# A change to a kernel

A Trainium2 kernel in raw Bass. Each change is traced through the code before it is run; then its result is given, and at the end why.

## The inputs

From the reference program:

~~~python
D_MODEL = 1024
BATCH = 1
SEQ = 512
DEPTH = 2
DEC_BATCH = 1
DEC_SEQ = 512
PAST_LEN = 128
N_META = 16
N_MIXERS = 2
N_ATTN_LAYERS = (DEPTH + 1) // 2
N_SSD_LAYERS = DEPTH // 2
EPS = 1e-6
MLA_HEADS = 16
QK_NOPE_DIM = 64
QK_ROPE_DIM = 32
QK_HEAD_DIM = QK_NOPE_DIM + QK_ROPE_DIM
V_HEAD_DIM = 64
Q_LORA_RANK = 384
KV_LORA_RANK = 256
ROPE_BASE = 10000.0
Q_BLOCK = 128
D_INNER = 2 * D_MODEL
SSD_HEAD_DIM = 64
SSD_HEADS = D_INNER // SSD_HEAD_DIM
SSD_GROUPS = 4
HEADS_PER_GROUP = SSD_HEADS // SSD_GROUPS
D_STATE = 128
D_CONV = 5
CONV_DIM = D_INNER + 2 * SSD_GROUPS * D_STATE
CHUNK = 128
META_PAD = CHUNK - N_META
FFN_HIDDEN = -(-8 * D_MODEL // (3 * 256)) * 256
kernel_name = 'hybrid_mla_ssd_encoder'
~~~

The reference program's inputs, by name, type and shape:

~~~text
x_prompt: float32 [1, 512, 1024]
x_sample: float32 [1, 512, 1024]
meta_tokens: float32 [16, 1024]
mix_norm: float32 [2, 1024]
ffn_norm: float32 [2, 1024]
mla_w_in: float32 [1, 1024, 672]
mla_q_norm: float32 [1, 384]
mla_kv_norm: float32 [1, 256]
mla_w_q_up: float32 [1, 384, 1536]
mla_w_kv_up: float32 [1, 256, 2048]
mla_q_head_norm: float32 [1, 96]
mla_k_head_norm: float32 [1, 96]
mla_w_out: float32 [1, 1024, 1024]
ssd_w_in: float32 [1, 1024, 5184]
ssd_conv_w: float32 [1, 5, 3072]
ssd_conv_b: float32 [1, 3072]
ssd_dt_bias: float32 [1, 2, 32]
ssd_a_log: float32 [1, 2, 32]
ssd_d: float32 [1, 32]
ssd_norm: float32 [1, 2048]
ssd_w_out: float32 [1, 2048, 1024]
ffn_w_gate: float32 [2, 1024, 2816]
ffn_w_up: float32 [2, 1024, 2816]
ffn_w_down: float32 [2, 2816, 1024]
final_norm: float32 [1024]
~~~

## The kernel

This version passes the check below. Parts that the changes do not touch are left out, as marked.

~~~python
import math
from contextlib import ExitStack, contextmanager
import numpy as np
import concourse.bass as bass
from concourse import mybir
F32 = mybir.dt.float32
F32R = mybir.dt.float32r
I32 = mybir.dt.int32
ALU = mybir.AluOpType
ACT = mybir.ActivationFunctionType
AX_X = mybir.AxisListType.X
AX_XY = mybir.AxisListType.XY
P = 128
D_MODEL = 1024
N_META = 16
SEQ = 512
NSEQ = 2
L = N_META + SEQ
T = NSEQ * L
# ... lines 20 to 22 left out
NB = 3
NT = T // NB
CB = NC // NB
KD = D_MODEL // P
EPS = 1e-6
HEADS, NOPE, ROPE, VD = 16, 64, 32, 64
QK = NOPE + ROPE
PAIRS = HEADS // 2
Q_RANK, KV_RANK = 384, 256
KQ, KKV = Q_RANK // P, KV_RANK // P
D_INNER, GROUPS, D_STATE, D_CONV, SHEADS, SP_ = 2048, 4, 128, 5, 32, 64
CONV_TILES = (D_INNER + 2 * GROUPS * D_STATE) // P
Z_TILES = D_INNER // P
TILES_PER_GROUP = Z_TILES // GROUPS
HPG = SHEADS // GROUPS
FFN = 2816
F_TILES = FFN // P
F_STEP = 2
F_STEPS = F_TILES // F_STEP
BLK = 8
CK = 128
CPS = SEQ // CK
WIN = NSEQ * CPS
WINS = WIN + NSEQ
HALF = 4
# ... lines 48 to 60 left out
KB = 5
KW = NSEQ * KB
# ... lines 63 to 66 left out
RING = 4
# ... lines 68 to 73 left out
U_FFN = F_TILES * 3
U_DT = 1
U_SSD_IN = CONV_TILES + Z_TILES
U_SSD_OUT = Z_TILES * KD // BLK
# ... lines 78 to 83 left out
U0_FFN1 = U0_SSD_OUT + U_SSD_OUT
# ... lines 85 to 87 left out
def unit_v(g):
    return U0_PAIR + 3 * g + 1
V_Z = U0_SSD_IN + CONV_TILES
# ... lines 91 to 96 stand in the diff
                  ("q_norm", KQ), ("kv_norm", KKV), ("q_head", 2), ("k_nope", 1), ("k_rope", 1),
                  ("conv", CONV_TILES * (D_CONV + 1)), ("skip", Z_TILES), ("ssd_norm", Z_TILES)):
# ... lines 99 to 101 left out
C_IDENT, C_PAIR, C_UPPER, C_LOWER, C_ONES, C_STRICT_LOWER, C_STRICT_UPPER, C_MASK = (P * k for k in range(8))
M_QE, M_QO, M_KE, M_KO, M_ROPE = range(5)
# ... lines 104 to 109 stand in the diff
    def _value(self, which, sem):
        n = (self.seen, self.made)[which].get(sem.name, 0)
        for i, per in self.running:
            if per[which].get(sem.name, 0):
                n = i * per[which][sem.name] + n
        return n
    def want(self, sem, k=1):
        self.seen[sem.name] = self.seen.get(sem.name, 0) + k
        return self._value(0, sem)
    def ahead(self, sem, k=1):
        return self._value(0, sem) + k
    def adds(self, sem, k=1):
        self.made[sem.name] = self.made.get(sem.name, 0) + k
        return k
    def given(self, sem):
        assert self.made.get(sem.name, 0) > 0
        return self._value(1, sem)
# ... lines 127 to 143 left out
def seqs(ap):
    return ap.rearrange("p (s n) -> p s n", s=NSEQ)
# ... lines 146 to 169 left out
PREP, STATS = prep_orders()
# ... lines 171 to 175 left out
def real(ap):
    return seqs(ap)[:, :, N_META:]
def encoder(nc, tensors):
    base = ExitStack()
    def sem(name):
        return base.enter_context(nc.semaphore(name))
    def sb(name, shape, dt=F32, stack=None):
        return (stack or base).enter_context(nc.sbuf_tensor(name, shape, dt))
    x_d, w_d, cols_d, rows_d, const_d, trig_d, out_d = (tensors[n] for n in INPUTS + ("out",))
    saved_d = nc.dram_tensor("saved", (KD, P, T), F32, kind="Internal").ap()
# ... lines 186 to 191 stand in the diff
    Whi = [sb(f"Whi{s}", [P, BLK, P], F32R) for s in range(2)]
    Wlo = [sb(f"Wlo{s}", [P, BLK, P], F32R) for s in range(2)]
    H = sb("H", [P, KD, T])
    cols = sb("cols", [P, NCOLS])
# ... lines 196 to 201 stand in the diff
    KS = sb("KS", [CW, 2, KW])
    MX, SSUM, SINV = (sb(n, [CW, RING]) for n in ("MX", "SSUM", "SINV"))
# ... lines 204 to 214 left out
    def col(name, k=0, n=1):
        return cols[:, COLS[name] + k:COLS[name] + k + n]
# ... lines 217 to 222 stand in the diff
        KR = [sb(f"KR{h}", [P, T], F32, s) for h in range(2)]
        with ExitStack() as s2:
            SSQ = [sb(f"SSQ{k}", [P, T], F32, s2) for k in range(2)]
            CF = [sb(f"CF{k}", [P, T], F32, s2) for k in range(2)]
# ... lines 227 to 231 left out
    trig_k = KR[1][:, 0:L]
    trig_q = RMS[:].rearrange("p (h l) -> p h l", h=2)
    with ExitStack() as s:
# ... lines 235 to 242 stand in the diff
        ROWS = sb("ROWS", [P, 2, 2, SHEADS], F32, s)
        SKIPR, SSY, DIAG = sb("SKIPR", [P, SHEADS], F32, s), sb("SSY", [P, WIN, GROUPS], F32, s), sb("DIAG", [P, CPS], F32, s)
# ... lines 245 to 270 left out
    with ExitStack() as s:
# ... lines 272 to 277 left out
        BCH1, CCH1 = (sb(n, [P, SEQ], F32, s) for n in ("BCH1", "CCH1"))
        GD = sb("GD", [P, CPS, CK], F32, s)
        LHS1 = sb("LHS1", [P, 2, SEQ], F32R, s)
# ... lines 281 to 286 stand in the diff
    with ExitStack() as s:
        QHI, QLO, KHI, KLO = ([sb(f"{n}{h}", [P, T], F32R, s) for h in range(2)] for n in ("QHI", "QLO", "KHI", "KLO"))
        V = [sb(f"V{k}", [CW, KW, 2, P], F32, s) for k in range(2)]
        O = [sb(f"O{k}", [CW, KW, P], F32, s) for k in range(2)]
        KFT = sb("KFT", [2 * KW, CW], F32, s)
    PS = base.enter_context(nc.psum_tensor("PS", [P, 8, 512], F32))
# ... lines 293 to 307 left out
    def wide(ap, n):
        return ap.unsqueeze(2).broadcast_to([P, ap.shape[1], n])
    def behind(i, k):
# ... lines 311 to 316 stand in the diff
    w_full = [sem(f"w_full{s}") for s in range(2)]
    w_free = [sem(f"w_free{s}") for s in range(2)]
    to_vector = [sem(f"to_vector{b}") for b in range(2)]
    to_scalar = [sem(f"to_scalar{b}") for b in range(2)]
    grp_free = [sem(f"grp_free{b}") for b in range(2)]
    vec_steps, act_steps, pool_steps = sem("vec_steps"), sem("act_steps"), sem("pool_steps")
    const_in = sem("const_in")
    x_in = [sem(f"x_in{k}") for k in range(KD)]
    h_ready = sem("h_ready")
    hi_ready, u_ready = sem("hi_ready"), sem("u_ready")
    sq_full, sq_free, sum_ready = sem("sq_full"), sem("sq_free"), sem("sum_ready")
    stat_full, row_ready = sem("stat_full"), sem("row_ready")
    rms_ready = sem("rms_ready")
    trig_in, rope_sq, rope_ready = sem("trig_in"), sem("rope_sq"), sem("rope_ready")
    prep_full, prep_taken, stats_full, stats_taken = (sem(n) for n in ("prep_full", "prep_taken", "stats_full", "stats_taken"))
    q_squared, k_squared, q_turned, kr_taken = (sem(n) for n in ("q_squared", "k_squared", "q_turned", "kr_taken"))
    ks_ready, qs_ready = sem("ks_ready"), sem("qs_ready")
    ks_out, ks_in, k_scaled = sem("ks_out"), sem("ks_in"), sem("k_scaled")
    k_hi, k_lo, q_hi, q_lo = (sem(n) for n in ("k_hi", "k_lo", "q_hi", "q_lo"))
    sc_full, nb_ready, p_full, pt_full = (sem(n) for n in ("sc_full", "nb_ready", "p_full", "pt_full"))
    pt_vector, pt_scalar, rinv_ready = sem("pt_vector"), sem("pt_scalar"), sem("rinv_ready")
    ov_full, o_evicted, w_high = sem("ov_full"), sem("o_evicted"), sem("w_high")
    o_split = sem("o_split")
    gate_ready, silu_ready, hid_ready = sem("gate_ready"), sem("silu_ready"), sem("hid_ready")
    hid_hi, hid_split = sem("hid_hi"), sem("hid_split")
    out_ready, out_done = sem("out_ready"), sem("out_done")
    yc_ready, ys_ready, xt_full, xt_taken = (sem(n) for n in ("yc_ready", "ys_ready", "xt_full", "xt_taken"))
    xt_out, bc_out = ([sem(f"{n}{k}") for k in range(2)] for n in ("xt_out", "bc_out"))
# ... lines 345 to 360 left out
    dt_turned, spread_full, spread_taken = sem("dt_turned"), sem("spread_full"), sem("spread_taken")
    ssd_rms, h_back = sem("ssd_rms"), [sem(f"h_back{k}") for k in range(HBACK)]
# ... lines 363 to 368 stand in the diff
    def _(sp):
        c = Counts()
        def load(u, s):
            sp.dma_start(Wraw[s][:], w_d[u].rearrange("p (k m) -> p k m", m=P)
                         if isinstance(u, int) else
                         w_d[bass.ds(u, 1)].rearrange("o p (k m) -> p (o k) m", m=P)).then_inc(raw_full[s], 16)
        def load_z(group, q):
            u, v = V_Z + group * TILES_PER_GROUP, V_Z + group * TILES_PER_GROUP + q
            sp.wait_ge(w_full[v % 2], c.want(w_full[v % 2]))
# ... lines 378 to 381 left out
        def load_out(n):
            v, u = V_OUT + n, U0_SSD_OUT + n // (NSEQ * CPS) * CPS + n % CPS // 2
            sp.wait_ge(w_full[v % 2], c.want(w_full[v % 2]))
            at = n % 2 * HALF * P
# ... lines 386 to 388 left out
        def load_groups(i):
            g, s, k = i // NSEQ, i % NSEQ, i % 2
            cs, at = slice(s * CPS, (s + 1) * CPS), s * L + N_META
# ... lines 392 to 456 left out
        def load_units(u0, s0, n):
            with sp.Fori(0, n // 2) as i, \
                    c.rounds(n // 2, i,
                             {w_full[0]: 1, w_full[1]: 1},
                             {}):
                for k in range(2):
                    s = (s0 + k) % 2
                    sp.wait_ge(w_full[s], c.want(w_full[s]))
                    load(i * 2 + (u0 + k), s)
            if n % 2:
                s = (s0 + n - 1) % 2
                sp.wait_ge(w_full[s], c.want(w_full[s]))
                load(u0 + n - 1, s)
        def load_last_step(u0, s0):
            for k, at in enumerate(LAST_STEP):
                s = (s0 + k) % 2
                sp.wait_ge(w_full[s], c.want(w_full[s]))
                load(u0 + at, s)
# ... lines 475 to 494 left out
        for n in range(SCAN + CPS):
            i, k = divmod(n, CPS)
            if k == 0 and i + 1 < GROUPS * NSEQ:
                if i:
                    sp.wait_ge(y_full, n)
                    sp.wait_ge(s2_ready, n)
                else:
                    sp.wait_ge(cleared, 2)
                load_groups(i + 1)
            if n + 2 < SCAN:
                sp.wait_ge(f_full, 2 * n + 2)
                load_rows(n + 2)
            if n + 1 < SCAN:
                if n:
                    sp.wait_ge(yz_done, n)
# ... lines 510 to 518 stand in the diff
        sp.wait_ge(out_done, 16 * NSEQ * KD)
    @block.gpsimd
    def _(pool):
        c = Counts()
        def split(s, loads=1):
            pool.wait_ge(raw_full[s], c.want(raw_full[s], 16 * loads))
            pool.wait_ge(w_free[s], c.want(w_free[s]))
            pool.tensor_tensor(Whi[s][:], Wraw[s][:], ones.unsqueeze(1).broadcast_to([P, BLK, P]), ALU.mult)\
                .then_inc(pool_steps, c.adds(pool_steps))
            pool.wait_ge(pool_steps, c.given(pool_steps))
            pool.tensor_tensor(Wlo[s][:], Wraw[s][:], Whi[s][:].bitcast(F32), ALU.subtract)\
                .then_inc(w_full[s], c.adds(w_full[s]))
        def split_units(u0, n):
            per = {pool_steps: 2, w_full[0]: 1, w_full[1]: 1}
            with pool.Fori(0, n // 2) as i, \
                    c.rounds(n // 2, i,
                             {raw_full[0]: 16, raw_full[1]: 16, w_free[0]: 1, w_free[1]: 1},
                             per):
                for k in range(2):
                    split((u0 + k) % 2)
            if n % 2:
                split((u0 + n - 1) % 2)
# ... lines 541 to 629 left out
        for n in range(SCAN - 2, SCAN + 3):
            c.want(raw_full[(V_OUT + n) % 2], 16)
# ... lines 632 to 638 stand in the diff
            h = real_half(H[:, k, :], 0)
            pool.tensor_tensor(h, h, real_half(RMS[:], 0), ALU.mult).then_inc(out_pool, 1)
    @block.tensor
    def _(pe):
        c = Counts()
        now = {"slot": None, "release": None}
        def mm(out, lhsT, rhs, start=True, stop=True):
            ins = pe.matmul(out, lhsT, rhs, start=start, stop=stop, skip_group_check=True)
            if now["release"] is not None:
                ins.then_inc(w_free[now["release"]], c.adds(w_free[now["release"]]))
                now["release"] = None
            return ins
        def enter_unit(u):
            s = u % 2
            pe.wait_ge(w_full[s], c.want(w_full[s]))
            now["release"], now["slot"] = now["slot"], s
        def product(out, blocks, Xhi, Xlo, kts, ready=None, inside=None):
# ... lines 656 to 666 left out
        def real_product(out, blocks, Xhi, Xlo, kts, at, ready=None, inside=None):
# ... lines 668 to 703 left out
        def sums_by_part(bank, k, src, rhs, w0=0, w1=KW):
# ... lines 705 to 734 left out
        def project(out, s, blocks, kts, i0=0, i1=None):
# ... lines 736 to 743 left out
        def project_k(p, s, bank=A_PREP):
# ... lines 745 to 750 left out
        def project_q(x, s, part, bank=A_PREP):
# ... lines 752 to 761 left out
        def project_v(g, part, bank=A_PREP):
# ... lines 763 to 922 left out
        def feed_forward(u0, b0, meta):
            b = [b0]
            def grp():
                b[0] ^= 1
                return b[0] ^ 1
# ... lines 928 to 935 left out
            def column(u, ready=None, inside=None):
                g = grp()
                enter_unit(u)
                pe.wait_ge(grp_free[g], c.want(grp_free[g]))
                times_u(g, ready, inside).then_inc(to_vector[g], c.adds(to_vector[g]))
            def half_column(bank, s, ready=None, free=None):
                for kt in range(KD):
                    if ready is not None:
                        pe.wait_ge(ready, c.want(ready))
                    for p, (W, X) in enumerate(((Whi, Uhi), (Whi, Ulo), (Wlo, Uhi))):
                        ins = mm(PS[:, bank, :], W[now["slot"]][:, kt, :], real_half(X[:, kt, :], s),
                                 start=(kt == 0 and p == 0), stop=(kt == KD - 1 and p == 2))
# ... lines 948 to 971 stand in the diff
            def after_tile(kt):
                if kt == 0:
# ... lines 974 to 978 left out
            def after_real_tile(kt):
                if kt == 2:
                    pe.wait_ge(sum_ready, c.want(sum_ready))
                    sums_by_window(2, WIN, SS).then_inc(stat_full, c.adds(stat_full))
# ... lines 983 to 992 left out
            else:
                first, second = u0 % 2, (u0 + 1) % 2
                pe.wait_ge(w_full[first], c.want(w_full[first]))
                pe.wait_ge(grp_free[0], c.want(grp_free[0]))
                now["slot"] = first
                half_column(0, 0, u_half[0])
                pe.wait_ge(w_full[second], c.want(w_full[second]))
                pe.wait_ge(grp_free[1], c.want(grp_free[1]))
# ... lines 1001 to 1003 left out
                half_column(1, 1, u_half[1]).then_inc(to_vector[0], c.adds(to_vector[0]))
                now["slot"] = second
                half_column(4, 1, None, first_free).then_inc(to_vector[1], c.adds(to_vector[1]))
                enter_unit(u0 + 2)
# ... lines 1008 to 1013 stand in the diff
                             {w_full[0]: 3, w_full[1]: 3, grp_free[0]: 6, grp_free[1]: 6, hid_split: F_STEP},
                             {w_free[0]: 3, w_free[1]: 3, to_vector[0]: 6, to_vector[1]: 6}):
                column(u0 + 2 * F_STEP)
# ... lines 1017 to 1019 left out
            at = u0 + 2 * F_STEP + per * (F_STEPS - 2)
# ... lines 1021 to 1300 left out
    def _(act):
        c = Counts()
        sq_by = [None]
        def squares(src, done, dst=SQ):
# ... lines 1305 to 1336 left out
        sq_by[0] = sum_ready
# ... lines 1338 to 1356 left out
        sq_by[0] = None
# ... lines 1358 to 1360 left out
        def take_k(p, s, bank=A_PREP):
# ... lines 1362 to 1371 left out
        def take_q(x, s, bank=A_PREP):
# ... lines 1373 to 1502 left out
        def feed_forward(n):
            def silu():
                act.wait_ge(gate_ready, c.want(gate_ready))
                act.activation(SILU[:, 0:n], GATE[:, 0:n], ACT.Silu).then_inc(silu_ready, c.adds(silu_ready))
            def split(k, hi=HIDhi):
                act.wait_ge(hid_ready, c.want(hid_ready))
                act.activation(hi[:, k, 0:n], HID[:, 0:n], ACT.Copy).then_inc(hid_hi, c.adds(hid_hi))
            for k in range(F_STEP):
                silu()
                split(k)
            with act.Fori(0, F_STEPS - 2) as i, \
                    c.rounds(F_STEPS - 2, i,
                             {gate_ready: F_STEP, hid_ready: F_STEP},
                             {silu_ready: F_STEP, hid_hi: F_STEP}):
                for k in range(F_STEP):
                    silu()
                    split(k)
            for k in range(F_STEP):
                silu()
                split(k, LASThi)
# ... lines 1523 to 1634 left out
        def high_rows(r, j):
# ... lines 1636 to 1638 left out
            act.activation(YThi[:, j, :], PS[:, turn_bank(r, j), :], ACT.Copy,
                           scale=col("ssd_norm", r // NSEQ * TILES_PER_GROUP + j)).then_inc(t_hi, 1)
# ... lines 1641 to 1690 left out
        act.wait_ge(sq_by[0], c.want(sq_by[0]))
        for k in range(KD):
            high_half(1, k)
            if k < 4:
# ... lines 1695 to 1704 stand in the diff
                act.wait_ge(sq_free, c.want(sq_free))
            square(k)
        act.wait_ge(sq_free, c.want(sq_free))
        for s in range(NSEQ):
            act.wait_ge(h_half, s + 1)
            act.activation(real_half(SQRING[1][:], s), real_half(H[:, KD - 1, :], s), ACT.Square).then_inc(sq_half, 1)
        act.wait_ge(sq_full, c.given(sq_full))
        act.wait_ge(sq_half, NSEQ)
        for k in range(DVE_TILES, KD):
            h = real_half(H[:, k, :], 0)
            act.activation(h, h, ACT.Copy, scale=col("final", k)).then_inc(h_scaled, 1)
# ... lines 1716 to 1725 left out
    def _(vec):
# ... lines 1727 to 1767 left out
        def part_sum(bank, k, n=1):
            ap = PS[0:CW, bank, k * KW:(k + n) * KW]
            return ap if n == 1 else ap.rearrange("p (k w) -> p k w", w=KW)
        def step(ins):
            ins.then_inc(vec_steps, c.adds(vec_steps))
            vec.wait_ge(vec_steps, c.given(vec_steps))
# ... lines 1774 to 1824 left out
        def take_k(p, s, bank=A_PREP):
# ... lines 1826 to 1830 left out
        def take_v(g, part, bank=A_PREP):
# ... lines 1832 to 1992 left out
        def window_factor(sums, width, w0=0):
            r, v, tmp = (RT[:, k, w0:w0 + sums.shape[1]] for k in range(3))
            step(vec.tensor_scalar(v, sums, 1.0 / width, EPS, ALU.mult, ALU.add))
            rsqrt(r, v, tmp)
# ... lines 1997 to 2015 left out
            def grp():
                b[0] ^= 1
                return b[0] ^ 1
            def parted(ap):
                return banks(ap) if meta else seqs(ap[:, 0:n])
            def add_down(m, g, final):
                vec.wait_ge(to_vector[g], c.want(to_vector[g]))
                h = banks(H[:, m, :]) if meta else real(H[:, m, :])
                ins = vec.tensor_tensor(h, h, of(g), ALU.add)
                if final:
                    ins.then_inc(vec_steps, c.adds(vec_steps))
                    vec.wait_ge(vec_steps, c.given(vec_steps))
                    vec.sem_inc(grp_free[g], 1)
                    vec.sem_inc(h_ready, 1)
                else:
                    ins.then_inc(grp_free[g], c.adds(grp_free[g]))
# ... lines 2032 to 2108 left out
        for at, n, bank, x in ((0, WIN, 7, 0), (WIN, NSEQ, 6, 2 * SHEADS)):
# ... lines 2110 to 2168 left out
        at = WINS * SHEADS
# ... lines 2170 to 2313 left out
            vec.scalar_tensor_tensor(real_half(Ulo[:, k, :], s), real_half(H[:, k, :], s), col("ffn1", k),
                                     real_half(Uhi[:, k, :], s).bitcast(F32), ALU.mult, ALU.subtract)\
# ... lines 2316 to 2397 left out
        def tail_square(k):
            vec.wait_ge(sq_full, c.want(sq_full))
            if k > 1:
                vec.wait_ge(sq_free, c.given(sq_free))
# ... lines 2402 to 2409 stand in the diff
        vec.sem_inc(row_ready, 1)
        vec.wait_ge(spread_full, c.want(spread_full, 6))
        for k in range(DVE_TILES):
            vec.scalar_tensor_tensor(real(H[:, k, :]), real(H[:, k, :]), col("final", k), PS[:, 2:6:3, :],
                                     ALU.mult, ALU.mult).then_inc(out_ready, 1)
        for k in range(DVE_TILES, KD):
            h = real_half(H[:, k, :], 1)
            vec.scalar_tensor_tensor(h, h, col("final", k), PS[:, 5, :], ALU.mult, ALU.mult).then_inc(out_ready, 1)
    base.close()
def blocks(w, kt_first=True):
# ... lines 2420 to 2515 left out
def kernel(**inputs):
# ... lines 2517 to 2530 left out
    tensors = {n: nc.dram_tensor("in_" + n, v.shape, mybir.dt.from_np(v.dtype), kind="ExternalInput").ap()
               for n, v in arrays.items()}
    tensors["out"] = nc.dram_tensor("out", (KD, P, T), F32, kind="ExternalOutput").ap()
# ... lines 2534 to 2537 left out
~~~

## The check

Each version is built for the chip and then run in the instruction-level simulator with its race detector on. The run must end, and the outputs must be finite and agree with the reference within bounds. A version can fail by a data race, a semaphore race, a deadlock, NaN or inf, wrong values, a read of memory that it has not written, or a refusal by the build. The simulator fills memory that was never written with NaN and refuses most reads of bytes that still belong to an earlier tile.

## Change 1, to the kernel above

~~~diff
--- before.py
+++ after.py
@@ -91,6 +91,34 @@
 V_OUT = V_Z + Z_TILES
 V_FFN1 = V_OUT + GROUPS * NSEQ * KD // 2
 LAST_STEP = (0, 3, 4, 5, 1, 2, 6, 7)
+KH = KD // 2
+PRODUCT_PAIRS = 2 * (F_STEPS - 1)
+SLOTS = 5
+PLAIN = 2 * F_STEP
+HG = 2 * F_STEP
+GROUPS_DOWN = -(-F_TILES // HG)
+V_DOWN = V_FFN1 + 2
+S_A = V_DOWN % 2
+BANK_A, BANK_B, BANK_C, BANK_D = (3, 4), 6, 7, 5
+def product_order():
+    order = []
+    for p in range(PRODUCT_PAIRS):
+        order.append((p, 1))
+        if p:
+            order += [(p - 1, 4), (p - 1, 3)]
+        order += [(p, k) for k in ((6, 5, 2, 7) if p == PRODUCT_PAIRS - 1 else (2, 6, 5, 7))]
+    return order + [(PRODUCT_PAIRS - 1, 4), (PRODUCT_PAIRS - 1, 3)]
+PRODUCTS = product_order()
+AT = {x: t for t, x in enumerate(PRODUCTS)}
+QUADRANT = {2: 0, 7: 3, 4: 2, 3: 1}
+TAPS = {1: (0, 0), 6: (1, 1), 7: (2, 3)}
+def pair_units(u0, p):
+    base = u0 + PLAIN + 6 * (p // 2)
+    return (base, base + 4) if p % 2 == 0 else (base + 3, base + 5)
+def step_down(u0, i):
+    return u0 + PLAIN + 6 * i + 1 if i < F_STEPS - 1 else u0 + PLAIN + 6 * i
+def taken(p, q):
+    return 4 * p + {0: 1, 3: 2, 2: 3, 1: 4}[q]
 COLS = {}
 _n = 0
 for _name, _w in (("mix0", KD), ("ffn0", KD), ("mix1", KD), ("ffn1", KD), ("final", KD),
@@ -104,6 +132,11 @@
 NCONST = C_MASK + 5
 K_R1, K_R1SQ, K_A, K_B, K_A2, K_B2, K_RR, K_V, K_TMP, K_QS, K_KF, K_BV, K_RB = 0, 1, 2, 3, 4, 5, 6, 7, 9, 11, 13, 15, 16
 INPUTS = ("x", "w", "cols", "rows", "const", "trig")
+class Again:
+    def __init__(self, sem, given):
+        self.sem, self.given = sem, given
+    def at(self, n):
+        return self.given + n
 class Counts:
     def __init__(self):
         self.seen, self.made, self.running = {}, {}, []
@@ -186,6 +219,7 @@
     bc_d = nc.dram_tensor("bc", (2 * GROUPS, P, T), F32, kind="Internal").ap()
     xt_d = nc.dram_tensor("xt", (P, WINS, (Z_TILES + GROUPS) * P), F32, kind="Internal").ap()
     z_d = nc.dram_tensor("zt", (GROUPS, WIN, P, GC), F32, kind="Internal").ap()
+    hid_d = nc.dram_tensor("hid", (F_TILES, P, NSEQ * SEQ), F32, kind="Internal").ap()
     keys_d = nc.dram_tensor("keyf", (PAIRS, 2 * KW, CW), F32, kind="Internal").ap()
     rows2_d = nc.dram_tensor("expo", (2, P, WIN * CK), F32, kind="Internal").ap()
     Wraw = [sb(f"Wraw{s}", [P, BLK, P]) for s in range(2)]
@@ -196,6 +230,8 @@
     const = sb("const", [P, NCONST])
     TOK = sb("TOK", [CW, 17, KW])
     SQ = sb("SQ", [P, T])
+    with ExitStack() as s:
+        OPS = sb("OPS", [P, 2, SEQ], F32R, s)
     SS = sb("SS", [P, T])
     RMS = sb("RMS", [P, T])
     RT = sb("RT", [P, 3, WINS])
@@ -217,6 +253,8 @@
     def tok(k, n=1):
         return TOK[:, k, :] if n == 1 else TOK[:, k:k + n, :]
     low = ExitStack()
+    with ExitStack() as s:
+        UF = [sb(f"UF{k}", [P, KD, T], F32, s) for k in range(2)]
     Uhi, Ulo = sb("Uhi", [P, KD, T], F32R, low), sb("Ulo", [P, KD, T], F32R, low)
     with ExitStack() as s:
         Chi, Clo = sb("Chi", [P, KQ + KKV, T], F32R, s), sb("Clo", [P, KQ + KKV, T], F32R, s)
@@ -235,8 +273,14 @@
         Ohi, Olo = sb("Ohi", [P, KD, T], F32R, s), sb("Olo", [P, KD, T], F32R, s)
     with ExitStack() as s:
         GATE, SILU, HID = (sb(n, [P, T], F32, s) for n in ("GATE", "SILU", "HID"))
-        HIDhi, HIDlo = sb("HIDhi", [P, F_STEP, T], F32R, s), sb("HIDlo", [P, F_STEP, T], F32R, s)
-        LASThi, LASTlo = sb("LASThi", [P, F_STEP, T], F32R, s), sb("LASTlo", [P, F_STEP, T], F32R, s)
+        with ExitStack() as s2:
+            HIDhi, HIDlo = sb("HIDhi", [P, F_STEP, T], F32R, s2), sb("HIDlo", [P, F_STEP, T], F32R, s2)
+            LASThi, LASTlo = sb("LASThi", [P, F_STEP, T], F32R, s2), sb("LASTlo", [P, F_STEP, T], F32R, s2)
+        with ExitStack() as s2:
+            T1, T2, T3 = (sb(n, [P, 2, KH, SEQ], F32R, s2) for n in ("T1", "T2", "T3"))
+        with ExitStack() as s2:
+            TF1, TF2, TF3 = (sb(n, [P, 2, KH, SEQ], F32, s2) for n in ("TF1", "TF2", "TF3"))
+            S1, S4 = (sb(n, [P, SEQ], F32, s2) for n in ("S1", "S4"))
     with ExitStack() as s:
         DT, EXPC, WST = (sb(n, [P, 2, WINS, SHEADS], F32, s) for n in ("DT", "EXPC", "WST"))
         DECAY = sb("DECAY", [P, 2, WIN, SHEADS], F32, s)
@@ -281,6 +325,18 @@
         JUNK = sb("JUNK", [P, GC], F32, s)
         G = [sb(f"G{k}", [P, CPS, CK], F32, s) for k in range(2)]
     LHS, X, BCH, CCH = [LHS0, LHS1], [X0, X1], [BCH0, BCH1], [CCH0, CCH1]
+    RAW = [Wraw[s][:, k * KH:(k + 1) * KH, :].rearrange("p k m -> p (k m)")
+           for s in (S_A, 1 - S_A) for k in range(2)]
+    R11, R12, R21, R22 = RAW
+    OPHI, OPLO = ([W[s][:, k * KH:(k + 1) * KH, :].rearrange("p k m -> p (k m)")
+                   for s in (S_A, 1 - S_A) for k in range(2)] for W in (Whi, Wlo))
+    OPHI.insert(2, OPS[:, 0])
+    OPLO.insert(2, OPS[:, 1])
+    FACTOR = {1: R11, 2: R12, 3: S4[:], 4: R22, 5: S1[:], 6: R11, 7: R21}
+    SG = [t[:, k * SEQ:(k + 1) * SEQ] for t in (GATE, SILU) for k in range(2)]
+    HQ = [t[:, k * SEQ:(k + 1) * SEQ] for t in (HID, SQ) for k in range(2)]
+    HH = [T1[:].rearrange("p a (f h) n -> p (a f) (h n)", h=NSEQ), Uhi[:, 0:HG, 0:NSEQ * SEQ]]
+    HL = [T2[:].rearrange("p a (f h) n -> p (a f) (h n)", h=NSEQ), Ulo[:, 0:HG, 0:NSEQ * SEQ]]
     SQRING, FIRST_RING = (SS, SQ, GATE, SILU), (SS, SQ, KR[0], SSQ[1])
     TA, TB = ([t[:, k * GC:(k + 1) * GC] for k in range(2)] for t in (SQ, SS))
     KX = RMS[:, 0:GC]
@@ -311,6 +367,18 @@
         return STB[:, k if i % 2 == 0 else CPS - 2 - k, :]
     def real_half(ap, s):
         return ap[:, s * L + N_META:(s + 1) * L]
+    def turned_half(ap):
+        return ap[:, 0:KH, L + N_META:2 * L]
+    def operand(k):
+        if k in (5, 6, 7):
+            t = {5: T1, 6: T2, 7: T3}[k]
+            return t[:, 0], t[:, 1]
+        if k == 4:
+            return turned_half(Uhi), turned_half(Ulo)
+        k0, s = {1: (0, 0), 2: (KH, 0), 3: (KH, 1)}[k]
+        return tuple(ap[:, k0:k0 + KH, s * L + N_META:(s + 1) * L] for ap in (Uhi, Ulo))
+    def bank_of(p, k):
+        return {2: BANK_B, 5: BANK_C, 3: BANK_C}.get(k, BANK_A[p % 2])
     def real_group(b):
         return PS[:, NB * b:NB * b + NSEQ, 0:SEQ]
     raw_full = [sem(f"raw_full{s}") for s in range(2)]
@@ -363,6 +431,16 @@
     first_free = sem("first_free")
     tail_half, h_half, sq_half, h_scaled = (sem(n) for n in ("tail_half", "h_half", "sq_half", "h_scaled"))
     factors_in, out_pool, tail_spread = sem("factors_in"), sem("out_pool"), sem("tail_spread")
+    prod_done, tapped = Again(sc_full, HEADS * KW), Again(nb_ready, HEADS * KW)
+    quad_taken, quad_silu = Again(p_full, HEADS * KW), Again(pt_vector, HEADS * KW)
+    sum_made, high_made, low_made = (Again(x, HEADS * KW) for x in (pt_scalar, rinv_ready, ov_full))
+    quarter_in, quad_out = ([Again(x, 2 * 16) for x in x_in[k:k + 4]] for k in (0, 4))
+    b11_ready, t1_made, t2_made, t3_made = (Again(x, HEADS) for x in (k_hi, k_lo, q_hi, q_lo))
+    t4_made, t_high = Again(q_turned, HEADS), Again(qs_ready, HEADS)
+    t_ready, third_taken = Again(k_squared, HEADS), Again(kr_taken, HEADS)
+    plain_hid, plain_out = Again(q_squared, NSEQ * HEADS), Again(trig_in, 3 * 16)
+    hid_in = [Again(ks_out, PAIRS * 16), Again(ks_in, (HEADS - 1) * 16), *(Again(x, GROUPS * 16) for x in bc_out)]
+    down_high, down_ready, down_added = Again(o_evicted, HEADS * KW), Again(prep_full, len(PREP)), Again(prep_taken, len(PREP))
     u_half, third_full = [sem(f"u_half{s}") for s in range(NSEQ)], sem("third_full")
     block = base.enter_context(nc.Block())
     @block.sync
@@ -510,9 +588,79 @@
                 load_gate(n + 1)
             if CPS <= n and n - 2 < SCAN:
                 load_out(n - 2)
-        n = U_FFN - len(LAST_STEP)
-        load_units(U0_FFN1, V_FFN1, n)
-        load_last_step(U0_FFN1 + n, V_FFN1 + n)
+        def load_quarter(p, q):
+            sp.dma_start(RAW[q], w_d[pair_units(U0_FFN1, p)[q // 2]][:, q % 2 * SEQ:(q % 2 + 1) * SEQ])\
+                .then_inc(quarter_in[q].sem, 16)
+        def save_plain(k):
+            sp.wait_ge(plain_hid.sem, plain_hid.at(k + 1))
+            sp.dma_start(hid_d[k], HID[:, 0:NSEQ * SEQ]).then_inc(plain_out.sem, 16)
+        def save_quadrant(p, q):
+            sp.wait_ge(quad_taken.sem, quad_taken.at(taken(p, q)))
+            sp.dma_start(hid_d[F_STEP * (p // 2 + 1) + q // 2, :, q % 2 * SEQ:(q % 2 + 1) * SEQ], HQ[q])\
+                .then_inc(quad_out[q].sem, 16)
+        def load_down(n):
+            s = (V_DOWN + n) % 2
+            if n >= HG * (GROUPS_DOWN - 1):
+                load(step_down(U0_FFN1, F_STEPS - 1) + n % HG, s)
+                return
+            for k in range(2):
+                if n < 2:
+                    sp.wait_ge(low_made.sem, low_made.at(AT[PRODUCT_PAIRS - 1, ((6, 2), (7, 4))[n][k]] + 1))
+                sp.dma_start(Wraw[s][:, k * HALF:(k + 1) * HALF, :].rearrange("p k m -> p (k m)"),
+                             w_d[step_down(U0_FFN1, 2 * (n // HG) + k) + n % HG // 2]
+                             [:, n % 2 * HALF * P:(n % 2 + 1) * HALF * P]).then_inc(raw_full[s], 16)
+        def load_hidden(g):
+            if g == 0:
+                sp.wait_ge(plain_out.sem, plain_out.at(16 * F_STEP))
+                sp.wait_ge(prod_done.sem, prod_done.at(AT[PRODUCT_PAIRS - 1, 5] + 1))
+            elif g == 1:
+                sp.wait_ge(prod_done.sem, prod_done.at(len(PRODUCTS)))
+            else:
+                sp.wait_ge(down_added.sem, down_added.at(g - 1))
+            for q in range(4):
+                sp.wait_ge(quad_out[q].sem, quad_out[q].at(16 * min(2 * g + 1, F_STEPS - 1)))
+            for k in range(min(HG, F_TILES - HG * g)):
+                sp.dma_start(HL[g % 2][:, k, :].bitcast(F32), hid_d[HG * g + k]).then_inc(hid_in[k].sem, 16)
+        load_units(U0_FFN1, V_FFN1, PLAIN)
+        for s in (S_A, 1 - S_A):
+            sp.wait_ge(w_full[s], c.want(w_full[s]))
+            for q in (0, 1) if s == S_A else (2, 3):
+                load_quarter(0, q)
+        save_plain(0)
+        for p in range(PRODUCT_PAIRS):
+            more = p + 1 < PRODUCT_PAIRS
+            if more:
+                sp.wait_ge(sum_made.sem, sum_made.at(4 * p + 4))
+                load_quarter(p + 1, 1)
+                sp.wait_ge(low_made.sem, low_made.at(AT[p, 6] + 1))
+                load_quarter(p + 1, 0)
+            if p and p % 2 == 0:
+                save_quadrant(p - 1, 2)
+            if more:
+                sp.wait_ge(low_made.sem, low_made.at(AT[p, 7] + 1))
+                load_quarter(p + 1, 2)
+            if p == 0:
+                save_plain(1)
+            if p and p % 2 == 0:
+                save_quadrant(p - 1, 1)
+            if more:
+                sp.wait_ge(low_made.sem, low_made.at(AT[p, 4] + 1))
+                load_quarter(p + 1, 3)
+            if p % 2:
+                if not more:
+                    load_down(0)
+                    load_down(1)
+                    load_hidden(0)
+                save_quadrant(p, 0)
+                save_quadrant(p, 3)
+        save_quadrant(PRODUCT_PAIRS - 1, 2)
+        save_quadrant(PRODUCT_PAIRS - 1, 1)
+        load_hidden(1)
+        for n in range(2, F_TILES):
+            sp.wait_ge(w_full[(V_DOWN + n) % 2], c.want(w_full[(V_DOWN + n) % 2]))
+            load_down(n)
+            if n % HG == 2 and n // HG + 1 < GROUPS_DOWN and n > HG:
+                load_hidden(n // HG + 1)
         for k in range(KD):
             sp.wait_ge(out_ready, k + 1)
             sp.dma_start(real_half(out_d[k], 1), real_half(H[:, k, :], 1)).then_inc(out_done, 16)
@@ -632,7 +780,29 @@
         for s in range(2):
             c.want(w_free[s])
         pool.wait_ge(sum_ready, SUMS_TO_FFN1)
-        split_units(V_FFN1 + 3, U_FFN - 3)
+        split((V_FFN1 + 3) % 2)
+        def low_factor(j):
+            pool.wait_ge(high_made.sem, high_made.at(j + 1))
+            pool.tensor_tensor(OPLO[j % SLOTS], FACTOR[PRODUCTS[j][1]], OPHI[j % SLOTS].bitcast(F32), ALU.subtract)\
+                .then_inc(low_made.sem, 1)
+        def factor_sums(p):
+            for q in range(4):
+                pool.wait_ge(quarter_in[q].sem, quarter_in[q].at(16 * (p + 1)))
+            pool.tensor_tensor(S1[:], R21, R22, ALU.add).then_inc(sum_made.sem, 1)
+            pool.wait_ge(sum_made.sem, sum_made.at(4 * p + 1))
+            pool.tensor_tensor(R21, R11, R21, ALU.subtract).then_inc(sum_made.sem, 1)
+            pool.wait_ge(sum_made.sem, sum_made.at(4 * p + 2))
+            pool.tensor_tensor(R11, S1[:], R11, ALU.subtract).then_inc(sum_made.sem, 1)
+            pool.wait_ge(sum_made.sem, sum_made.at(4 * p + 3))
+            pool.tensor_tensor(S4[:], R12, R11, ALU.subtract).then_inc(sum_made.sem, 1)
+        for j, (p, k) in enumerate(PRODUCTS):
+            if k == 6:
+                factor_sums(p)
+            low_factor(j)
+        for n in range(F_TILES):
+            if n < 2:
+                pool.wait_ge(prod_done.sem, prod_done.at(len(PRODUCTS) - 3 + 3 * n))
+            split((V_DOWN + n) % 2, 2 if n < HG * (GROUPS_DOWN - 1) else 1)
         pool.wait_ge(factors_in, 1)
         for k in range(DVE_TILES, KD):
             pool.wait_ge(h_scaled, k - DVE_TILES + 1)
@@ -948,24 +1118,73 @@
                         if free is not None and kt == 0 and p == 0:
                             ins.then_inc(free, 1)
                 return ins
-            def last_tile(g, blocks):
+            def last_tile(g, blocks, hi, lo):
                 for s in range(NSEQ):
                     for k, blk in enumerate(blocks):
-                        for p, (W, X) in enumerate(((Whi, LASThi), (Whi, LASTlo), (Wlo, LASThi))):
+                        for p, (W, X) in enumerate(((Whi, hi), (Whi, lo), (Wlo, hi))):
                             ins = mm(PS[:, NB * g + s, 0:SEQ], W[now["slot"]][:, blk, :], X[:, k, s * SEQ:(s + 1) * SEQ],
                                      start=(k == 0 and p == 0), stop=(k == F_STEP - 1 and p == 2))
                     if s == 0:
                         ins.then_inc(tail_half, 1)
                 ins.then_inc(to_vector[g], c.adds(to_vector[g]))
+            def factor_product(t):
+                p, k = PRODUCTS[t]
+                bank, (hi, lo) = bank_of(p, k), operand(k)
+                pe.wait_ge(low_made.sem, low_made.at(t + 1))
+                if k == 1:
+                    if p == 0:
+                        pe.wait_ge(grp_free[1], c.ahead(grp_free[1]))
+                    elif p > 1:
+                        pe.wait_ge(quad_taken.sem, quad_taken.at(taken(p - 2, 2)))
+                elif k == 2:
+                    if p == 0:
+                        pe.wait_ge(third_taken.sem, third_taken.at(1))
+                    else:
+                        pe.wait_ge(quad_taken.sem, quad_taken.at(taken(p - 1, 0)))
+                elif k == 5:
+                    if p:
+                        pe.wait_ge(quad_taken.sem, quad_taken.at(taken(p - 1, 1)))
+                elif k == 3:
+                    pe.wait_ge(quad_taken.sem, quad_taken.at(taken(p, 3)))
+                else:
+                    pe.wait_ge(tapped.sem, tapped.at(3 * p + {6: 1, 7: 2, 4: 3}[k]))
+                if p == 0 and k in (6, 5, 7, 4):
+                    pe.wait_ge(t_ready.sem, t_ready.at({6: 1, 5: 2, 7: 3, 4: 4}[k]))
+                fresh = k in (1, 2, 5)
+                for kt in range(KH):
+                    for j, (W, X) in enumerate(((OPHI, hi), (OPHI, lo), (OPLO, hi))):
+                        ins = mm(PS[:, bank, :], W[t % SLOTS][:, kt * P:(kt + 1) * P], X[:, kt, :],
+                                 start=(fresh and kt == 0 and j == 0), stop=(kt == KH - 1 and j == 2))
+                ins.then_inc(prod_done.sem, 1)
+            def down_group(n):
+                for m in range(KD):
+                    if m % 2 == 0:
+                        enter_unit(V_DOWN + HG * n + m // 2)
+                    g = grp()
+                    pe.wait_ge(grp_free[g], c.want(grp_free[g]))
+                    if n == 0 and m == 1:
+                        pe.wait_ge(quad_taken.sem, quad_taken.at(4 * PRODUCT_PAIRS))
+                    for k, blk in enumerate((0, 1, HALF, HALF + 1)):
+                        if m == 0:
+                            pe.wait_ge(down_ready.sem, down_ready.at(HG * n + k + 1))
+                        for p, (W, X) in enumerate(((Whi, HH[n % 2]), (Whi, HL[n % 2]), (Wlo, HH[n % 2]))):
+                            for s in range(NSEQ):
+                                ins = mm(PS[:, NB * g + s, 0:SEQ], W[now["slot"]][:, blk + m % 2 * F_STEP, :],
+                                         X[:, k, s * SEQ:(s + 1) * SEQ],
+                                         start=(k == 0 and p == 0), stop=(k == HG - 1 and p == 2))
+                    ins.then_inc(to_vector[g], c.adds(to_vector[g]))
             def down(u, hi=HIDhi, lo=HIDlo):
-                pe.wait_ge(hid_split, c.want(hid_split, F_STEP))
+                if meta:
+                    pe.wait_ge(hid_split, c.want(hid_split, F_STEP))
+                else:
+                    pe.wait_ge(down_ready.sem, down_ready.at(F_TILES))
                 for m in range(KD):
                     if m % (BLK // F_STEP) == 0:
                         enter_unit(u + m // (BLK // F_STEP))
                     g = grp()
                     pe.wait_ge(grp_free[g], c.want(grp_free[g]))
-                    if m == KD - 1 and hi is LASThi and not meta:
-                        last_tile(g, [m * F_STEP % BLK + k for k in range(F_STEP)])
+                    if m == KD - 1 and not meta:
+                        last_tile(g, [m * F_STEP % BLK + k for k in range(F_STEP)], hi, lo)
                         return
                     times_hid(g, [m * F_STEP % BLK + k for k in range(F_STEP)], hi, lo)\
                         .then_inc(to_vector[g], c.adds(to_vector[g]))
@@ -1008,6 +1227,14 @@
                 real_product(PS[:, 6:8, :], range(KD), Uhi, Ulo, range(KD), lambda n: n * L + N_META, None,
                              after_real_tile).then_inc(third_full, 1)
             column(u0 + 3)
+            if not meta:
+                for t in range(len(PRODUCTS)):
+                    factor_product(t)
+                b[0] = 0
+                for n in range(GROUPS_DOWN - 1):
+                    down_group(n)
+                down(V_DOWN + HG * (GROUPS_DOWN - 1), HH[1], HL[1])
+                return b[0]
             per = 2 * F_STEP + 2
             with pe.Fori(0, F_STEPS - 2) as i, \
                     c.rounds(F_STEPS - 2, i,
@@ -1695,10 +1922,79 @@
                 square(k)
         high_part(SCAN + 2)
         last_squares()
+        act.wait_ge(sq_by[0], c.want(sq_by[0]))
+        for k in range(KH):
+            act.activation(TF3[:, 1, k, :], real_half(H[:, k, :], 0), ACT.Copy, scale=col("ffn1", k))\
+                .then_inc(b11_ready.sem, 1)
         act.wait_ge(spread_full, c.want(spread_full))
         act.activation(real(RMS[:]), PS[:, 2:6:3, :], ACT.Copy).then_inc(rms_ready, c.adds(rms_ready))
-        feed_forward(NSEQ * SEQ)
-        act.wait_ge(sq_by[0], c.want(sq_by[0]))
+        def plain_silu():
+            act.wait_ge(gate_ready, c.want(gate_ready))
+            act.activation(SILU[:, 0:NSEQ * SEQ], GATE[:, 0:NSEQ * SEQ], ACT.Silu)\
+                .then_inc(silu_ready, c.adds(silu_ready))
+        def high_operand(made, at, hi, lo):
+            act.wait_ge(made.sem, made.at(at))
+            act.activation(hi, lo.bitcast(F32), ACT.Copy).then_inc(t_high.sem, 1)
+        def high_factor(j):
+            p, k = PRODUCTS[j]
+            if j < 3:
+                act.wait_ge(third_full, 1)
+            else:
+                act.wait_ge(prod_done.sem, prod_done.at(max(j - SLOTS, 0) + 1))
+            if k in (1, 2, 4):
+                q = {1: 0, 2: 1, 4: 3}[k]
+                act.wait_ge(quarter_in[q].sem, quarter_in[q].at(16 * (p + 1)))
+            else:
+                act.wait_ge(sum_made.sem, sum_made.at(4 * p + {5: 1, 7: 2, 6: 3, 3: 4}[k]))
+            act.activation(OPHI[j % SLOTS], FACTOR[k], ACT.Copy).then_inc(high_made.sem, 1)
+        def tap(t):
+            p, k = PRODUCTS[t]
+            q = TAPS[k][1]
+            act.wait_ge(prod_done.sem, prod_done.at(t + 1))
+            if p % 2:
+                if p == 1:
+                    act.wait_ge(plain_out.sem, plain_out.at(16 * F_STEP))
+                else:
+                    act.wait_ge(quad_out[q].sem, quad_out[q].at(16 * (p // 2)))
+            elif p:
+                act.wait_ge(quad_taken.sem, quad_taken.at(taken(p - 1, q)))
+            elif q == 3:
+                act.wait_ge(plain_hid.sem, plain_hid.at(F_STEP))
+            act.activation((SG, HQ)[p % 2][q], PS[:, BANK_A[p % 2], :], ACT.Copy).then_inc(tapped.sem, 1)
+        def quadrant_silu(p, q):
+            act.wait_ge(quad_taken.sem, quad_taken.at(taken(p, q)))
+            act.activation(SG[q], SG[q], ACT.Silu).then_inc(quad_silu.sem, 1)
+        high_operand(t1_made, KH, T1[:, 0], T1[:, 1])
+        plain_silu()
+        high_operand(t2_made, KH, T2[:, 0], T2[:, 1])
+        high_factor(0)
+        high_factor(1)
+        plain_silu()
+        high_operand(t3_made, 1, T3[:, 0], T3[:, 1])
+        high_factor(2)
+        silus = {}
+        for p in range(0, PRODUCT_PAIRS, 2):
+            for q, k, later in ((0, 2, 2), (3, 7, 3), (2, 4, 2), (1, 3, 2)):
+                silus.setdefault(AT[p, k] + later, []).append((p, q))
+        for t, (p, k) in enumerate(PRODUCTS):
+            if t and t + SLOTS - 1 < len(PRODUCTS):
+                high_factor(t + SLOTS - 1)
+            if t == 3:
+                high_operand(t4_made, 1, turned_half(Uhi), turned_half(Ulo))
+            if k in TAPS:
+                tap(t)
+            if t == 0:
+                high_factor(3)
+                high_factor(4)
+            for x in silus.get(t, ()):
+                quadrant_silu(*x)
+        assert max(silus) < len(PRODUCTS)
+        for n in range(GROUPS_DOWN):
+            for k in range(min(HG, F_TILES - HG * n)):
+                act.wait_ge(hid_in[k].sem, hid_in[k].at(16 * (n + 1)))
+                if n > 1 and k == 0:
+                    act.wait_ge(down_added.sem, down_added.at(n - 1))
+                act.activation(HH[n % 2][:, k, :], HL[n % 2][:, k, :].bitcast(F32), ACT.Copy).then_inc(down_high.sem, 1)
         for k in range(KD - 1):
             act.wait_ge(h_ready, c.want(h_ready))
             if k >= 4:
@@ -2402,8 +2698,128 @@
             if k:
                 done = sum_ready if k == KD - 2 else sq_free
                 vec.tensor_tensor(SS[:], SS[:], SQRING[(k - 1) % 3 + 1][:], ALU.add).then_inc(done, c.adds(done))
+        def turned(dst, k, of, sub):
+            return vec.scalar_tensor_tensor(dst, of, col("ffn1", k), sub, ALU.mult, ALU.subtract)
+        def first_difference(k):
+            vec.wait_ge(b11_ready.sem, b11_ready.at(k + 1))
+            turned(TF1[:, 1, k, :], k, real_half(H[:, k, :], 1), TF3[:, 1, k, :])\
+                .then_inc(t1_made.sem, 1)
+        def second_difference(k):
+            vec.wait_ge(t1_made.sem, t1_made.at(k + 1))
+            turned(TF2[:, 1, k, :], KH + k, real_half(H[:, KH + k, :], 1), TF1[:, 1, k, :])\
+                .then_inc(t2_made.sem, 1)
+        def fourth_difference():
+            f = turned_half(UF[1])
+            vec.wait_ge(t_ready.sem, t_ready.at(1))
+            for k in range(KH):
+                ins = turned(f[:, k, :], KH + k, real_half(H[:, KH + k, :], 0), T2[:, 0, k, :].bitcast(F32))
+            step(ins)
+            vec.tensor_tensor(f, f, T2[:, 1].bitcast(F32), ALU.subtract).then_inc(t4_made.sem, 1)
+        def low_operand(n, hi, lo):
+            vec.wait_ge(t_high.sem, t_high.at(n))
+            vec.tensor_tensor(lo, lo.bitcast(F32), hi.bitcast(F32), ALU.subtract).then_inc(t_ready.sem, 1)
+        def take_quadrant(p, q):
+            k = {0: 2, 3: 7, 2: 4, 1: 3}[q]
+            ps, at, by = PS[:, bank_of(p, k if q != 3 else 5), :], (SG, HQ)[p % 2][q], real_half(RMS[:], q % 2)
+            vec.wait_ge(prod_done.sem, prod_done.at(AT[p, k] + 1))
+            if q != 2:
+                vec.wait_ge(tapped.sem, tapped.at(3 * p + {0: 1, 1: 2, 3: 3}[q]))
+                step(vec.tensor_tensor(ps, at, ps, ALU.add))
+            if p % 2 == 0:
+                vec.tensor_tensor(at, ps, by, ALU.mult).then_inc(quad_taken.sem, 1)
+                return
+            step(vec.tensor_tensor(ps, ps, by, ALU.mult))
+            vec.wait_ge(quad_silu.sem, quad_silu.at(4 * (p // 2) + {0: 1, 3: 2, 2: 3, 1: 4}[q]))
+            if q == 2 and p > 1:
+                vec.wait_ge(quad_out[q].sem, quad_out[q].at(16 * (p // 2)))
+            vec.tensor_tensor(at, ps, SG[q], ALU.mult).then_inc(quad_taken.sem, 1)
+        def low_hidden(n, k):
+            vec.wait_ge(down_high.sem, down_high.at(HG * n + k + 1))
+            vec.tensor_tensor(HL[n % 2][:, k, :], HL[n % 2][:, k, :].bitcast(F32), HH[n % 2][:, k, :].bitcast(F32),
+                              ALU.subtract).then_inc(down_ready.sem, 1)
+        def add_down(m, g, final):
+            vec.wait_ge(to_vector[g], c.want(to_vector[g]))
+            ins = vec.tensor_tensor(real(H[:, m, :]), real(H[:, m, :]), real_group(g), ALU.add)
+            if final:
+                step(ins)
+                vec.sem_inc(grp_free[g], 1)
+                vec.sem_inc(h_ready, 1)
+            else:
+                ins.then_inc(grp_free[g], c.adds(grp_free[g]))
+        rms = real(RMS[:])
+        gate_, hid_, silu_ = (seqs(t[:, 0:NSEQ * SEQ]) for t in (GATE, HID, SILU))
+        first_difference(0)
+        first_difference(1)
+        vec.wait_ge(stat_full, c.want(stat_full))
+        window_factor(PS[:, 2, 0:WIN], D_MODEL)
+        vec.sem_inc(row_ready, 1)
+        first_difference(2)
+        first_difference(3)
+        second_difference(0)
+        second_difference(1)
+        vec.wait_ge(rms_ready, c.want(rms_ready))
+        vec.wait_ge(to_vector[0], c.want(to_vector[0]))
+        step(vec.tensor_tensor(gate_, real_group(0), rms, ALU.mult))
+        vec.sem_inc(grp_free[0], 1)
+        vec.sem_inc(gate_ready, 1)
+        vec.wait_ge(to_vector[1], c.want(to_vector[1]))
+        step(vec.tensor_tensor(hid_, real_group(1), rms, ALU.mult))
+        vec.sem_inc(grp_free[1], 1)
+        second_difference(2)
+        second_difference(3)
+        vec.wait_ge(silu_ready, c.want(silu_ready))
+        vec.tensor_tensor(hid_, hid_, silu_, ALU.mult).then_inc(plain_hid.sem, 1)
+        vec.wait_ge(third_full, 1)
+        step(vec.tensor_tensor(gate_, PS[:, 6:8, :], rms, ALU.mult))
+        vec.sem_inc(third_taken.sem, 1)
+        vec.sem_inc(gate_ready, 1)
+        vec.wait_ge(t2_made.sem, t2_made.at(KH))
+        vec.tensor_tensor(TF3[:, 1], TF2[:, 1], TF3[:, 1], ALU.subtract)\
+            .then_inc(t3_made.sem, 1)
+        low_operand(2, T2[:, 0], T2[:, 1])
+        low_operand(1, T1[:, 0], T1[:, 1])
+        low_operand(3, T3[:, 0], T3[:, 1])
+        vec.wait_ge(to_vector[0], c.want(to_vector[0]))
+        fourth_difference()
+        vec.wait_ge(plain_out.sem, plain_out.at(16))
+        step(vec.tensor_tensor(hid_, real_group(0), rms, ALU.mult))
+        vec.sem_inc(grp_free[0], 1)
+        vec.wait_ge(silu_ready, c.want(silu_ready))
+        vec.tensor_tensor(hid_, hid_, silu_, ALU.mult).then_inc(plain_hid.sem, 1)
+        low_operand(4, turned_half(Uhi), turned_half(Ulo))
+        for p in range(PRODUCT_PAIRS):
+            take_quadrant(p, 0)
+            take_quadrant(p, 3)
+            if p == PRODUCT_PAIRS - 1:
+                low_hidden(0, 0)
+                low_hidden(0, 1)
+            take_quadrant(p, 2)
+            if p == PRODUCT_PAIRS - 1:
+                low_hidden(0, 2)
+                low_hidden(0, 3)
+            take_quadrant(p, 1)
         b = 0
-        feed_forward(b, tail_square, False)
+        for n in range(GROUPS_DOWN - 1):
+            for m in range(KD):
+                add_down(m, b, False)
+                b ^= 1
+                if 0 <= m - 3 < min(HG, F_TILES - HG * (n + 1)):
+                    low_hidden(n + 1, m - 3)
+            vec.wait_ge(grp_free[0], c.given(grp_free[0]))
+            vec.wait_ge(grp_free[1], c.given(grp_free[1]))
+            vec.sem_inc(down_added.sem, 1)
+        for m in range(KD - 1):
+            add_down(m, b, True)
+            b ^= 1
+            if m and m < KD - 2:
+                tail_square(m - 1)
+        for s, ready in enumerate((tail_half, to_vector[b])):
+            vec.wait_ge(ready, c.want(ready))
+            h = real_half(H[:, KD - 1, :], s)
+            vec.tensor_tensor(h, h, PS[:, NB * b + s, 0:SEQ], ALU.add).then_inc(h_half, 1)
+            if s == 0:
+                tail_square(KD - 3)
+        tail_square(KD - 2)
         vec.wait_ge(stat_full, c.want(stat_full))
         step(vec.tensor_reduce(RT[:, 2, 0:WIN], PS[:, 2, 0:2 * WIN].rearrange("p (a w) -> p w a", a=2), AX_X, ALU.add))
         window_factor(RT[:, 2, 0:WIN], D_MODEL)
~~~

### Trace

1. Hunks in order.
   - Constants: `PRODUCT_PAIRS`, `PRODUCTS`, `TAPS`, `bank_of` data (banks 3/4, 6, 7; 5 is named only), `taken`.
   - `Again`: offsets on reused semaphores.
   - DRAM `hid_d`; SBUF `OPS` placed under `SS`; `UF` aliasing `Uhi/Ulo`; `T1..T3` and `TF1..TF3` from the start of the old HID splits, `S1` and `S4` behind them.
   - Views `RAW`, `OPHI/OPLO` (5 slots), `FACTOR`, `SG`, `HQ`, `HH`, `HL`.
   - sp: quarter loads, quadrant saves, hidden reloads.
   - pool: factor sums and low parts.
   - PE: seven products per pair, then the down groups.
   - act: high parts, taps, silu.
   - vec: operand differences, `take_quadrant`, down adds.

2. Sizes. `F_STEPS` = 11, so `PRODUCT_PAIRS` = 20 and there are 140 products. The order begins (0,1),(0,2),(0,6),(0,5),(0,7),(1,1),(0,4),(0,3). It ends (19,1)=131, (18,4), (18,3), (19,6)=134, (19,5)=135, (19,2)=136, (19,7)=137, (19,4)=138, (19,3)=139.

3. Factor algebra. Pool makes S1=A21+A22, then R21=A11-A21 (S3), R11=S1-A11 (S2) and S4=A12-S2. Is R11 overwritten while product 1 still needs it? Pool's `low_factor` of (p,1) comes before `factor_sums(p)` and waits on `high_made`, and `factor_sums(p)` waits on `sum_made`, raised by Pool's later instructions, before it writes R11, so both reads are done. Product 2 reads R12, which is not overwritten. This is sound.

4. Operand algebra.
   - T1=B12-B11 and T2=B22-T1.
   - `TF3[:,1] = TF2 - TF3` gives B22-T1-B11 = B22-B12, which is T3.
   - `fourth_difference` gives B21-T2, the negated T4, so product 4 must be added. It is accumulated in bank A, which fits.
   - It overwrites the B12 region of `Ulo` only after the wait on `to_vector[0]` for the last plain column. The reader is finished.

5. Weight slots. Slots 0 and 1 lie in W[S_A], last read by unit u0+2; `high_factor(0..2)` waits for `third_full`. Slots 3 and 4 lie in the other W, read by column u0+3; `high_factor(3)` waits for `prod_done` 1, and PE completes matmuls in order. Slot 2 overlays `SS`; its last reader before, the window sums, was issued before `third_full`. A later j waits for product j-5. At the end pool waits for 137 before rewriting S_A (slots 0 and 1 are products 135 and 136) and for 140 before the other (138, 139). Each count fits.

6. Raw quarters. R12 is reloaded after `sum_made` 4p+4, which follows low (p,2) for p<19. R11 waits for low 6, R21 for low 7 and R22 for low 4. `load_down(0)` waits for low (19,6) and (19,2), and `load_down(1)` for (19,7) and (19,4). `load_hidden(0)` overwrites T2 after product (19,5), which follows (19,6). No overlap is left.

7. PSUM occupancy. Bank 3 for (0,1) waits for `grp_free[1]`. Bank 6 for (0,2) waits for `third_taken`, which also frees bank 7 for (0,5). (p,1) for p>1 waits for `taken(p-2,2)`. (p,2), (p,5) and (p,3) wait for `taken(p-1,0)`, `taken(p-1,1)` and `taken(p,3)`. Products 6, 7 and 4 wait for the tap before them. Two engines are kept off one bank.

8. Cycles of waits, p=0 and 1. Act at t=0 taps product 1, then makes high 3 and 4. Silu of (0,0) is at t=3, (0,3) at 7, (0,2) at 8, (0,1) at 9. Vec takes quadrants 0, 3, 2, 1; those need products at indices 1, 4, 6 and 7. PE at index 8, (1,2), needs `taken(0,0)`=1; (1,5) needs `taken(0,1)`=4, which needs index 7. All lie behind, so no cycle appears. In the last pair, (19,2) needs `taken(18,0)`, also behind.

9. What does each bank hold?
   - Bank A: P1, tapped to q0; +P6 = U2, tapped to q1; +P7 = U3, tapped to q3; +P4 = C21.
   - Bank B: P2, so q0 = P1+P2.
   - Bank C: P5 with `start`, since `fresh = k in (1, 2, 5)`; P3 is later added there without it.
   - The required results are C22=U3+P5 and C12=U2+P5+P3. Expanding the latter: A11B11 + S2(B22-T1) + S1T1 + (A12-S2)B22 = A11B12 + A12B22. So bank C must still hold P5 alone when P3 arrives.

10. Does it? `take_quadrant(0,3)` has `ps` = bank 7 (`k if q != 3 else 5`) and `at` = SG[3] = U3. Since q != 2, it runs `step(vec.tensor_tensor(ps, at, ps, ALU.add))`. The output is `ps`, so bank 7 becomes U3+P5. Then `at` = `ps`*rms and `quad_taken` reaches 2. PE's (0,3) waits for exactly that value, `quad_taken.at(taken(p, 3))`, then accumulates P3 with `start=False`.

11. Does PSUM restore P5? The Trainium skill's PSUM page says that VectorE writes leave the has_written bits alone, and that a matmul without first_mm accumulates onto the engine-written data where the bit is set. P5's own matmuls set the bits over all 512 columns. Bank 7 therefore becomes U3+P5+P3, and `take_quadrant(0,1)` adds SG[1]=U2. The result is C12+U3, an extra whole term. Had the bits been clear, P5 would be lost, which is wrong as well.

12. Odd pair p=1: `step(vec.tensor_tensor(ps, ps, by, ALU.mult))` also leaves bank 7 scaled by the first-power row factor before P3 lands, so C12 there is rms*(U2 + rms*(U3+P5) + P3). Does another copy or a reload of P5 exist? No line writes bank 7 between (p,5) and (p,3) other than these. The error hits sequence half 1 (q%2 = 1) of the first tile in all 20 pairs, hence 20 of 22 hidden tiles. It passes through `hid_d`, the down groups and H[:, :, second half] to the output.

13. Remaining places. The vec adds read one PSUM input and write fp32, which is legal. `hid_d` reads wait for `plain_out` and all `quad_out` counts (16 for g=0, 48 for g=1). The values are finite. The full SBUF total cannot be formed, since allocations are left out; no new semaphores are made.

14. Weighing. The orderings traced hold, and the fault in steps 10 to 12 is certain on every schedule: bank 7 is overwritten in place before the third product accumulates there. The run is expected to end with finite outputs that miss the reference in the second sequence. A space refusal or an unseen race is only a small residue.

Verdict before the run: it gives wrong values (chance of passing: 4 in 100).

### Result

The version read memory that it had not written, or went out of bounds.

~~~text
RuntimeError: Attempt to read data for sbuf tensor T1 (id: 52) accessed memory that's potentially conflicting with
  - TF1 (line 216, 
~~~

## Why change 1 failed

Another version passed the same check. Against the failing version:

~~~diff
--- before.py
+++ after.py
@@ -1932,9 +1932,9 @@
             act.wait_ge(gate_ready, c.want(gate_ready))
             act.activation(SILU[:, 0:NSEQ * SEQ], GATE[:, 0:NSEQ * SEQ], ACT.Silu)\
                 .then_inc(silu_ready, c.adds(silu_ready))
-        def high_operand(made, at, hi, lo):
+        def high_operand(made, at, hi, exact):
             act.wait_ge(made.sem, made.at(at))
-            act.activation(hi, lo.bitcast(F32), ACT.Copy).then_inc(t_high.sem, 1)
+            act.activation(hi, exact, ACT.Copy).then_inc(t_high.sem, 1)
         def high_factor(j):
             p, k = PRODUCTS[j]
             if j < 3:
@@ -1958,19 +1958,21 @@
                     act.wait_ge(quad_out[q].sem, quad_out[q].at(16 * (p // 2)))
             elif p:
                 act.wait_ge(quad_taken.sem, quad_taken.at(taken(p - 1, q)))
-            elif q == 3:
+            elif q < 2:
+                act.wait_ge(silu_ready, c.given(silu_ready))
+            else:
                 act.wait_ge(plain_hid.sem, plain_hid.at(F_STEP))
             act.activation((SG, HQ)[p % 2][q], PS[:, BANK_A[p % 2], :], ACT.Copy).then_inc(tapped.sem, 1)
         def quadrant_silu(p, q):
             act.wait_ge(quad_taken.sem, quad_taken.at(taken(p, q)))
             act.activation(SG[q], SG[q], ACT.Silu).then_inc(quad_silu.sem, 1)
-        high_operand(t1_made, KH, T1[:, 0], T1[:, 1])
+        high_operand(t1_made, KH, T1[:, 0], TF1[:, 1])
         plain_silu()
-        high_operand(t2_made, KH, T2[:, 0], T2[:, 1])
+        high_operand(t2_made, KH, T2[:, 0], TF2[:, 1])
         high_factor(0)
         high_factor(1)
         plain_silu()
-        high_operand(t3_made, 1, T3[:, 0], T3[:, 1])
+        high_operand(t3_made, 1, T3[:, 0], TF3[:, 1])
         high_factor(2)
         silus = {}
         for p in range(0, PRODUCT_PAIRS, 2):
@@ -1980,7 +1982,7 @@
             if t and t + SLOTS - 1 < len(PRODUCTS):
                 high_factor(t + SLOTS - 1)
             if t == 3:
-                high_operand(t4_made, 1, turned_half(Uhi), turned_half(Ulo))
+                high_operand(t4_made, 1, turned_half(Uhi), turned_half(UF[1]))
             if k in TAPS:
                 tap(t)
             if t == 0:
@@ -2715,16 +2717,17 @@
                 ins = turned(f[:, k, :], KH + k, real_half(H[:, KH + k, :], 0), T2[:, 0, k, :].bitcast(F32))
             step(ins)
             vec.tensor_tensor(f, f, T2[:, 1].bitcast(F32), ALU.subtract).then_inc(t4_made.sem, 1)
-        def low_operand(n, hi, lo):
+        def low_operand(n, hi, exact, lo):
             vec.wait_ge(t_high.sem, t_high.at(n))
-            vec.tensor_tensor(lo, lo.bitcast(F32), hi.bitcast(F32), ALU.subtract).then_inc(t_ready.sem, 1)
+            vec.tensor_tensor(lo, exact, hi.bitcast(F32), ALU.subtract).then_inc(t_ready.sem, 1)
         def take_quadrant(p, q):
             k = {0: 2, 3: 7, 2: 4, 1: 3}[q]
-            ps, at, by = PS[:, bank_of(p, k if q != 3 else 5), :], (SG, HQ)[p % 2][q], real_half(RMS[:], q % 2)
+            of, at, by = PS[:, BANK_C if q == 3 else bank_of(p, k), :], (SG, HQ)[p % 2][q], real_half(RMS[:], q % 2)
+            ps = PS[:, BANK_D, :] if q == 3 else of
             vec.wait_ge(prod_done.sem, prod_done.at(AT[p, k] + 1))
             if q != 2:
                 vec.wait_ge(tapped.sem, tapped.at(3 * p + {0: 1, 1: 2, 3: 3}[q]))
-                step(vec.tensor_tensor(ps, at, ps, ALU.add))
+                step(vec.tensor_tensor(ps, at, of, ALU.add))
             if p % 2 == 0:
                 vec.tensor_tensor(at, ps, by, ALU.mult).then_inc(quad_taken.sem, 1)
                 return
@@ -2776,9 +2779,9 @@
         vec.wait_ge(t2_made.sem, t2_made.at(KH))
         vec.tensor_tensor(TF3[:, 1], TF2[:, 1], TF3[:, 1], ALU.subtract)\
             .then_inc(t3_made.sem, 1)
-        low_operand(2, T2[:, 0], T2[:, 1])
-        low_operand(1, T1[:, 0], T1[:, 1])
-        low_operand(3, T3[:, 0], T3[:, 1])
+        low_operand(2, T2[:, 0], TF2[:, 1], T2[:, 1])
+        low_operand(1, T1[:, 0], TF1[:, 1], T1[:, 1])
+        low_operand(3, T3[:, 0], TF3[:, 1], T3[:, 1])
         vec.wait_ge(to_vector[0], c.want(to_vector[0]))
         fourth_difference()
         vec.wait_ge(plain_out.sem, plain_out.at(16))
@@ -2786,7 +2789,7 @@
         vec.sem_inc(grp_free[0], 1)
         vec.wait_ge(silu_ready, c.want(silu_ready))
         vec.tensor_tensor(hid_, hid_, silu_, ALU.mult).then_inc(plain_hid.sem, 1)
-        low_operand(4, turned_half(Uhi), turned_half(Ulo))
+        low_operand(4, turned_half(Uhi), turned_half(UF[1]), turned_half(Ulo))
         for p in range(PRODUCT_PAIRS):
             take_quadrant(p, 0)
             take_quadrant(p, 3)
~~~

`first_difference` writes the exact first difference through one tensor: `turned(TF1[:, 1, k, :], ...)`, with four increments of `t1_made`. ScalarE then waits for all four in `high_operand(t1_made, KH, T1[:, 0], T1[:, 1])` and reads `lo.bitcast(F32)`, the same bytes under the name T1. The two `ExitStack` blocks place T1 to T3 and TF1 to TF3 at the same addresses with equal shapes. `bitcast` changes only the dtype, so the tensor is still T1, and nothing has written that half as T1. The bytes belong to TF1, and the message names exactly this pair. That the reader is this activation is likely, as it is the first read of T1 in program order.

The repair passes a separate `exact` operand: `TF1[:, 1]`, `TF2[:, 1]`, `TF3[:, 1]` and `turned_half(UF[1])`. Both `high_operand` and `low_operand` now read under the writer's name. T2 and T3 had the same mismatch, as did `Ulo` against `UF[1]`.

The rule that most reads must use the tensor that owns the bytes comes from the message and the stated check. For this fault only the checker objects: by the code, the bytes and the fp32 interpretation are identical and `t1_made` orders the read. The repair therefore satisfies the check without changing those data. The bank 7 fault in the same version is separate and would spoil values; not run.

The trace in hindsight. The algebra of step 4 holds, but the step stopped short. It checked the algebra, `TF3[:,1] = TF2 - TF3`, and treated TF and T as one buffer, never asking under which name each half is written and read. Setting `turned(TF1[:, 1, k, :]` beside `T1[:, 0], T1[:, 1]` would have shown the mismatch, and it is met before any product starts. Step 14 was therefore false where it expected the run to end with finite outputs, and the verdict of wrong values named a failure that the run never reached.

The fault in steps 10 to 12 is real by the code, though no run shows it. The passing version cures it with `ps = PS[:, BANK_D, :] if q == 3 else of`, leaving P5 in bank 7. Step 12 miscounted: even pairs are gates and odd pairs hidden values, and q=1 is the first tile only, so 10 of 22 hidden tiles are hit, not 20.

No step examined `tap` overwriting GATE after `plain_silu`. For q 0 at p=0 the failing version has no wait on the silu's completion; the passing version adds `act.wait_ge(silu_ready, c.given(silu_ready))`. Whether the race detector would have objected is not run.

To carry over. When a change overlays fp32 and fp32r tensors on the same bytes, match each read to the tensor name of its last writer. A `bitcast` of the other tensor keeps its own name, and most reads through it fail this check even when address, bits and semaphores are right.
